# Multi-block transformer forward pass ending in a top-2 mixture of experts

A Trainium2 kernel in Tile, and a series of changes to it. Each change is traced through the code, then its result is given.

The kernel runs 256 tokens of width 1024 through convolution, attention and feed-forward blocks and ends in `moe`. `Stream` loads weight chunks through `nc.sync` into `raw` and `more` tiles and splits most of them into high and low parts in `whi` and `wlo`, and TensorE multiplies each pair with three matmuls. `moe` loops over eight experts; `scatter` adds one expert's result to the four `xt` tiles while the next expert runs, and `overflow` repeats the experts inside an `If` for tokens beyond `NCAP` = 128. Buffers are slots shared by tag: 26 for `pair` in `pp`, eight for `row` in `rp`, five `mm` and three `aux` PSUM banks, and a `late` pool that takes the place of `more`. The framework derives all semaphores from who writes and reads each tile, and it schedules an `If` as one unit into which no outside instruction is mixed.

## The inputs

The reference program's inputs, by name, type and shape:

~~~text
x: float32 [1, 256, 1024]
positions: int32 [1, 256]
norm1_g: float32 [1, 1024]
w_in: float32 [1, 1024, 3744]
conv_dw_w: float32 [1, 31, 512]
conv_dw_b: float32 [1, 512]
conv_ln_g: float32 [1, 512]
conv_ln_b: float32 [1, 512]
w_conv_out: float32 [1, 512, 1024]
b_conv_out: float32 [1, 1024]
q_norm_g: float32 [1, 384]
w_uq: float32 [1, 384, 768]
kv_norm_g: float32 [1, 256]
w_ukv: float32 [1, 256, 1024]
w_mla_out: float32 [1, 512, 1024]
w_out: float32 [1, 1024, 1024]
norm2_g: float32 [1, 1024]
w_ffn_up: float32 [1, 1024, 5632]
ffn_dw_w: float32 [1, 3, 5632]
ffn_dw_b: float32 [1, 5632]
w_ffn_down: float32 [1, 2816, 1024]
norm_f_g: float32 [1024]
rel_bias_2: float32 [32, 16]
ev_norm_mix_2: float32 [1, 1024]
ev_w_in_2: float32 [1, 1024, 2048]
ev_pool_w_2: float32 [1, 4, 128, 128]
ev_pool_scale_2: float32 [1, 512]
ev_conv_w_2: float32 [1, 3, 512]
ev_w_out_2: float32 [1, 1024, 1024]
ev_norm_ffn_2: float32 [1, 1024]
ev_ffn_gate_2: float32 [1, 1024, 2816]
ev_ffn_up_2: float32 [1, 1024, 2816]
ev_ffn_down_2: float32 [1, 2816, 1024]
od_norm_mix_2: float32 [1, 1024]
od_w_qkv_2: float32 [1, 1024, 1280]
od_b_qkv_2: float32 [1, 1280]
od_sinks_2: float32 [1, 16]
od_w_o_2: float32 [1, 1024, 1024]
od_b_o_2: float32 [1, 1024]
od_norm_ffn_2: float32 [1, 1024]
od_router_2: float32 [1, 1024, 8]
od_exp_gate_2: float32 [1, 8, 1024, 3584]
od_exp_up_2: float32 [1, 8, 1024, 3584]
od_exp_down_2: float32 [1, 8, 3584, 1024]
final_norm_2: float32 [1024]
~~~

## The kernel

This version passes the check below. Parts that the changes do not touch are left out, as marked.

~~~python
import math
from collections import deque
from contextlib import ExitStack
import numpy as np
import concourse.bass as bass
import concourse.bacc as bacc
import concourse.tile as tile
from concourse import mybir
from concourse.bass_utils import run_bass_kernel_spmd
F32 = mybir.dt.float32
F32R = mybir.dt.float32r
I32 = mybir.dt.int32
AF = mybir.ActivationFunctionType
ALU = mybir.AluOpType
AX = mybir.AxisListType
PSUM = bass.MemoryType.PSUM
T = 256
D = 1024
KD = 8
FF = 2816
KF = 22
FE = 3584
NE = 8
H1 = 8
EPS = 1e-6
BAND = 384
TWO_PI = 6.283185307179586
C1 = 6.28125
C2 = 0.0019350051879882812
C3 = TWO_PI - C1 - C2
NCAP = 128
EARLY = 0
MANUAL = False
N_MORE = 5
LEAD0 = 8
LEAD1 = 13
N_HALF = 5
AHEAD = 3
NBG = 5
PG = 8
HASTE = 300
CONV_FIRST = 15
BRIEF = {"late_xe", "late_h", "late_ht", "late_o", "hl", "bias", "xqh", "xql", "K", "Q", "gate", "V", "P", "cy", "csq"}
PLAIN = {("conv_in", 0), ("conv_in", 1)} | {("gates", i) for i in range(PG)}
N_MM = 5
N_RAW = 6
N_PAIR = 26
def _tiles(w, cols, k0=0, kn=None):
    kt = w.shape[0] // 128
    kn = kt if kn is None else kn
    v = w.reshape(kt, 128, w.shape[1])[k0:k0 + kn][:, :, cols]
    return np.ascontiguousarray(v.transpose(1, 0, 2)).reshape(128, -1)
def _span(a, n):
    return np.arange(a, a + n)
def _perm_heads():
    return np.concatenate([np.concatenate([_span(64 * i, 64), _span(64 * (8 + i), 64)]) for i in range(8)])
def _dense_chunks():
    out = []
    def full(name, tag, k, starts, n=256):
        for s in starts:
            out.append((name, tag, _span(s, n), 0, k))
    for a in (0, 512, 256, 768):
        full("w_in", "conv_in", 8, [a])
# ... lines 64 to 67 left out
    for i in range(3):
        out.append(("w_in", "lat", qkv[256 * i:256 * i + 256], 0, 8))
    full("w_in", "gates", 8, [1696 + 256 * i for i in range(EARLY)])
    for half in range(2):
        cols = []
        for h in range(4 * half, 4 * half + 4):
            b = 96 * h
            cols += [_span(b, 96), _span(b + 80, 16), _span(b + 64, 16)]
        out.append(("w_uq", "uq", np.concatenate(cols), 0, 3))
    kn = np.concatenate([_span(128 * h, 64) for h in range(8)])
    vn = kn + 64
    out.append(("w_ukv", "ukv", np.concatenate([kn, vn]), 0, 2))
    full("w_in", "gates", 8, [1696 + 256 * i for i in range(EARLY, 8)])
    full("w_conv_out", "conv_out", 4, [0, 512], 512)
# ... lines 82 to 85 left out
    def down(name, tag):
        for c in range(4):
            for k0, kn in ((0, 8), (8, 8), (16, 6)):
                out.append((name, tag, _span(256 * c, 256), k0, kn))
    down("w_ffn_down", "down1")
    full("ev_w_in_2", "ev_in", 8, [0, 256, 1024, 1536, 1280, 1792, 512, 768])
# ... lines 92 to 95 left out
    down("ev_ffn_down_2", "down2")
    out.append(("od_w_qkv_2", "kv", _span(1024, 256), 0, 8))
    q = _perm_heads()
    for i in range(4):
        out.append(("od_w_qkv_2", "q", q[256 * i:256 * i + 256], 0, 8))
    full("od_w_o_2", "od_out", 8, [0, 256, 512, 768])
    return out
CHUNKS = _dense_chunks()
SIZES = [len(c[2]) * c[4] for c in CHUNKS]
STARTS = np.concatenate([[0], np.cumsum(SIZES)]).astype(np.int64) * 128
_VECS = [
# ... lines 107 to 109 left out
    ("ev_conv_w_2", 12), ("ev_norm_ffn_2", 8), ("od_norm_mix_2", 8), ("b_q", 8), ("b_kv", 2),
    ("od_b_o_2", 8), ("od_norm_ffn_2", 8), ("od_router_2", 64), ("trig", 3), ("count", 64),
]
POFF = {}
NP = 0
# ... lines 115 to 117 left out
def _vec(a):
    a = np.asarray(a)
    a = a.reshape(-1, a.shape[-1])
    r, c = a.shape
    return np.ascontiguousarray(a.reshape(r, c // 128, 128).transpose(2, 1, 0)).reshape(128, -1)
def _trig_columns():
    inv = (1.0 / (np.float32(10000.0) ** (np.arange(0, 32, 2, dtype=np.float32) / np.float32(32)))).astype(np.float32)
    p = np.arange(128)
    freq = inv[p % 16]
    turn = np.where(p < 96, 0.25, np.where(p < 112, 0.5, 0.0)).astype(np.float32)
    phase = (turn.astype(np.float64) * TWO_PI).astype(np.float32)
    return np.stack([freq, turn, phase], 1).astype(np.float32)
def _counts():
    t = np.arange(16, dtype=np.float32) + 1
    rows = [np.float32(1.0) / np.minimum(t, np.float32(w)) for w in (2, 4, 8, 16)]
    return np.broadcast_to(np.concatenate(rows).astype(np.float32), (128, 64))
def _buckets():
    nb, ex = 16, 8
    rel = np.arange(BAND) - 255
    n = np.abs(rel)
    nf = np.maximum(n, 1).astype(np.float32)
    large = ex + (np.log(nf / np.float32(ex)) / np.float32(math.log(128 / ex)) * np.float32(nb - ex)).astype(np.int32)
    large = np.minimum(large, nb - 1)
    b = np.where(rel > 0, nb, 0) + np.where(n < ex, n, large)
    return (np.arange(32)[:, None] == b[None, :]).astype(np.float32)
def _at(j, part):
    if part == 4:
        return 6 * j + 8 if j < 6 else 40
    return part + (6 * j - 2 if j else 0)
def _square_consts():
    i = np.eye(128, dtype=np.float32)
    u = np.triu(np.ones((128, 128), np.float32), 1)
    j = np.broadcast_to(np.arange(128, dtype=np.float32), (128, 128))
    return np.concatenate([i, u, j], 1)
# ... lines 152 to 187 left out
class Stream:
    def __init__(self, k, srcs, plain):
        self.k, self.srcs, self.plain, self.wide, self.lead = k, srcs, plain, None, LEAD0
        self.loaded = self.split = self.used = 0
        self.halves = [(i, q) for i, (_, n) in enumerate(srcs) for q in range(1 if i in plain else -(-n // 1024))]
        self.raw, self.parts = {}, {}
    def load(self, upto):
        nc = self.k.nc
        while self.loaded < min(upto, len(self.srcs)):
            i = self.loaded
            ap, n = self.srcs[i]
            more = self.wide is not None and (i - self.wide) % (N_RAW + N_MORE) < N_MORE
            t = (self.k.more if more else self.k.raw).tile([128, 2048], F32, name="raw")
            nc.sync.dma_start(t[:, :n], ap)
            self.raw[i] = t
            self.loaded += 1
    def halve(self):
# ... lines 205 to 213 left out
        hi = self.k.whi.tile([128, 1024], F32R, name="whi")
        lo = self.k.wlo.tile([128, 1024], F32R, name="wlo")
# ... lines 216 to 218 left out
        self.parts.setdefault(i, []).append((hi, lo, n))
    def next(self, kn, held=0):
        i = self.used
        self.load(i + self.lead)
        while self.split < len(self.halves) and (self.halves[self.split][0] <= i or self.ahead(i) < min(AHEAD, N_HALF - 2 - held)):
            self.halve()
        self.used += 1
        cols = self.srcs[i][1] // kn
        out = []
        for hi, lo, n in self.parts.pop(i):
            out += [(hi[:, c:c + cols], lo if lo is None else lo[:, c:c + cols]) for c in range(0, n, cols)]
        return out
    def ahead(self, i):
        return sum(len(v) for j, v in self.parts.items() if j > i)
class Act:
    def __init__(self, tiles):
        self.p = tiles
    def __getitem__(self, i):
        return self.p[i // 2][:, i % 2]
class Body:
    def __init__(self, tc, ctx, aps, dbg=None, stop=None):
        self.tc, self.nc, self.ctx, self.a, self.dbg_aps, self.stop = tc, tc.nc, ctx, aps, dbg or {}, stop
        self.bg = deque()
    def dbg(self, name, act, n=128):
        if name in self.dbg_aps:
            for i, t in enumerate(act.p):
                t = t if t.dtype == F32 else t.bitcast(F32)
                self.nc.gpsimd.dma_start(self.dbg_aps[name][:n, 2 * i:2 * i + 2], t[:n])
    def par(self, name, i=0, n=1):
        s, _ = POFF[name]
        return self.vecs[:, s + i:s + i + n]
    def pair(self, name, dt=F32, shape=(128, 2, 256)):
        return (self.bp if name in BRIEF and self.bp else self.pp).tile(list(shape), dt, name=name, tag="pair")
    def act(self, name, n, dt=F32):
        return Act([self.pair(name, dt) for _ in range(n // 2)])
    def parts(self, name, n=8):
        return self.act(name + "h", n, F32R), self.act(name + "l", n, F32R)
    def row(self, name, shape=(128, 256), dt=F32):
        return self.rp.tile(list(shape), dt, name=name, tag="row")
    def small(self, name, n):
        return self.sm.tile([128, n], F32, name=name, tag=f"s{n}")
    def bank(self, shape=(128, 2, 256), name="mm", bufs=N_MM):
        return self.ps.tile(list(shape), F32, name=name, bufs=bufs)
    def aux(self, shape=(128, 2, 256)):
        return self.bank(shape, "aux", 8 - N_MM)
    def run_bg(self, n=1):
        for _ in range(n):
            while self.bg:
                g = self.bg[0]
                if next(g, "end") == "end":
                    self.bg.popleft()
                    continue
                self.bg.rotate(-1)
                break
    def drain_bg(self):
        while self.bg:
            self.run_bg()
    def mm(self, out, a, b, start, stop):
        self.nc.tensor.matmul(out, a, b, start=start, stop=stop, skip_group_check=True)
    def next(self, kn, held=0):
        self.w = self.st.next(kn, held)
    def mm3(self, ps, kn, nf, x, k0=0, first=True, last=True, c0=0):
        for k, (hi, lo) in enumerate(self.w):
            xh, xl = (None, None) if lo is None else (x[0][k0 + k], x[1][k0 + k])
            for f in range(nf):
                cs = slice(c0 + 128 * f, c0 + 128 * f + 128)
                if lo is None:
                    self.mm(ps[:, f], hi[:, cs], x[2][k0 + k], first and k == 0 and f == 0, last and k == kn - 1)
                    continue
                self.mm(ps[:, f], hi[:, cs], xh, first and k == 0 and f == 0, False)
                self.mm(ps[:, f], hi[:, cs], xl, False, False)
                self.mm(ps[:, f], lo[:, cs], xh, False, last and k == kn - 1)
    def dense(self, x, kn=8, c0=0, new=True, k0=0):
        if new:
            self.next(kn)
        ps = self.bank()
        self.mm3(ps, kn, 2, x, k0, c0=c0)
        return ps
    def halve(self, h, l, src, scale=None):
        nc = self.nc
        if scale is None:
            nc.scalar.activation(h, src, AF.Copy)
            nc.vector.tensor_sub(l, src, h.bitcast(F32))
        else:
            nc.scalar.activation(h, src, AF.Identity, scale=scale)
            nc.vector.scalar_tensor_tensor(l, src, scale, h.bitcast(F32), op0=ALU.mult, op1=ALU.subtract)
    def halve_scaled(self, dst, j, src, name):
        for f in range(2):
            self.halve(dst[0][2 * j + f], dst[1][2 * j + f], src[:, f], self.par(name, 2 * j + f))
    def stat(self):
        return {"acc": self.pair("acc"), "n": 0}
    def stat_add(self, s, v):
        nc = self.nc
        if s["n"] == 0:
            nc.scalar.activation(s["acc"], v, AF.Square)
        else:
            sq = self.pair("sq")
            nc.scalar.activation(sq, v, AF.Square)
            nc.vector.tensor_add(s["acc"], s["acc"], sq)
        s["n"] += 1
    def total(self, tiles):
        ps = self.aux()
        for i, t in enumerate(tiles):
            self.mm(ps[:, 0], self.ones, t, i == 0, i == len(tiles) - 1)
        return ps[:, 0]
    def inv_rms(self, name, ps, n):
        r = self.row(name)
        self.nc.scalar.activation(r, ps, AF.Sqrt, scale=1.0 / n, bias=self.eps)
        self.nc.vector.reciprocal(r, r)
        return r
    def stat_rms(self, name, s, n=D):
        return self.inv_rms(name, self.total([s["acc"][:, 0], s["acc"][:, 1]]), n)
    def both(self, t):
        return t[:, None, :].to_broadcast([128, 2, 256])
    def body(self):
        tc, nc, ctx, a = self.tc, self.nc, self.ctx, self.a
        self.n_raw = N_RAW
        pool = lambda n, b, **kw: ctx.enter_context(tc.tile_pool(name=n, bufs=b, **kw))
# ... lines 337 to 340 left out
        self.bp = self.brief.enter_context(tc.tile_pool(name="bp", bufs=4 * N_MORE))
# ... lines 342 to 354 left out
        self.vecs = self.cp.tile([128, NP], F32, name="vecs")
# ... lines 356 to 358 left out
        self.sq = self.cp.tile([128, 384], F32, name="squares")
        nc.gpsimd.dma_start(self.sq, a["squares"])
        self.ident, self.upper, self.iota = (self.sq[:, 128 * i:128 * i + 128] for i in range(3))
        self.ones = self.cp.tile([128, 128], F32, name="ones")
        nc.vector.memset(self.ones, 1.0)
        self.eps = self.cp.tile([128, 1], F32, name="eps")
        nc.vector.memset(self.eps, EPS)
        self.st.load(3)
        self.identr = self.cp.tile([128, 128], F32R, name="identr")
# ... lines 368 to 405 left out
    def block1(self):
        nc = self.nc
        u = self.cp.tile([128, 4, 286], F32, name="wide")
# ... lines 409 to 447 left out
        self.gate_i = 0
        def gate():
            p = self.dense(self.xn)
            nc.scalar.activation(gates.p[self.gate_i], p, AF.Copy)
            self.gate_i += 1
            self.run_bg(NBG)
# ... lines 454 to 472 left out
        V = []
# ... lines 474 to 514 left out
        self.dbg("x1", self.x)
    def project(self, y, gname, bias=None):
        s, xn = self.stat(), self.parts("xn")
        for j in range(4):
            self.residual(j, self.dense(y), s, xn, gname, bias)
        self.rstd, self.xn = self.stat_rms("rstd", s), xn
    def residual(self, j, ps, s, xn, gname, bias=None):
        nc = self.nc
        x = self.x.p[j]
        if bias is None:
            nc.vector.tensor_add(x, ps, x)
        else:
            for f in range(2):
                nc.vector.scalar_tensor_tensor(x[:, f], ps[:, f], self.par(bias, 2 * j + f), x[:, f],
                                               op0=ALU.add, op1=ALU.add)
        self.stat_add(s, x)
        if xn is not None:
            self.halve_scaled(xn, j, x, gname)
# ... lines 533 to 563 left out
    def mla(self, V, o):
        nc = self.nc
        scale = 96.0 ** -0.5
        P, PT = {}, {}
# ... lines 568 to 583 left out
        def turn(h):
            ps = self.aux()
            for k in range(2):
                for q in range(2):
                    nc.tensor.transpose(ps[:, k, 128 * q:128 * q + 128], P[h][:, q, 128 * k:128 * k + 128], self.ident)
            t = self.pair("PT")
            nc.scalar.activation(t, ps, AF.Copy)
            PT[h] = t
# ... lines 592 to 608 left out
    def ffn_mul(self, g, u):
        h, l = self.pair("hh", F32R), self.pair("hl", F32R)
        self.nc.vector.tensor_mul(g, g, u)
        self.halve(h, l, g)
        self.hid[0].p.append(h)
        self.hid[1].p.append(l)
    def down(self, done):
        for j in range(4):
            ps = self.bank()
            for k0, kn in ((0, 8), (8, 8), (16, 6)):
                self.next(kn)
                self.mm3(ps, kn, 2, self.hid, k0, k0 == 0, k0 == 16)
            done(j, ps)
# ... lines 622 to 645 left out
        def done(j, ps):
            self.residual(j, ps, s, None, None)
            for f in (2 * j, 2 * j + 1):
                nc.scalar.activation(x2[f], self.x[f], AF.Identity, scale=self.par("norm_f_g", f))
            self.halve_scaled(xn, j, x2.p[j], "ev_norm_mix_2")
            self.stat_add(s2, x2.p[j])
# ... lines 652 to 662 left out
    def even(self):
        nc = self.nc
        rb = self.both(self.rstd)
        pw = self.pair("poolw", shape=(128, 4, 128))
        nc.gpsimd.dma_start(pw, self.a["pool_w"].rearrange("p (g c) -> p g c", g=4))
        u = self.wide
        nc.gpsimd.memset(u[:, :, :16], 0.0)
        ping = [self.cp.tile([128, 272], F32, name=f"ping{i}") for i in range(2)]
        for b in ping:
            nc.gpsimd.memset(b[:, :16], 0.0)
        y = self.parts("y")
        for i in range(2):
            p = self.dense(self.xn)
            nc.vector.tensor_mul(u[:, 2 * i:2 * i + 2, 16:272], p, rb)
        def pool():
            for g in range(4):
                ug = u[:, g, :272]
                for n in range(g + 1):
                    src, d = (ping[(n + 1) % 2] if n else ug), ping[n % 2]
                    nc.vector.tensor_add(d[:, 16:], src[:, 16:], src[:, 16 - (1 << n):272 - (1 << n)])
                yield
                t = self.row("pl")
                nc.vector.scalar_tensor_tensor(t, d[:, 16:], 0.5 ** (g + 1), ug[:, 16:],
                                               op0=ALU.mult, op1=ALU.subtract)
                nc.vector.tensor_mul(t[:, :16], d[:, 16:32], self.par("count", 16 * g, 16))
                nc.vector.tensor_sub(t[:, :16], t[:, :16], ug[:, 16:32])
                yield
                ps = self.aux()
                self.mm(ps[:, 0], pw[:, g], t, True, True)
                self.halve(y[0][g], y[1][g], ps[:, 0], self.par("ev_pool_scale_2", g))
                yield
        self.bg.append(pool())
        self.bias_table()
        cs = []
        for i in range(2):
            z, t, c = self.pair("z"), self.pair("t"), self.pair("c")
# ... lines 699 to 702 left out
            for f in range(2):
                w = lambda j: self.par("ev_conv_w_2", 3 * (2 * i + f) + j)
                nc.scalar.activation(c[:, f], z[:, f], AF.Identity, scale=w(2))
                nc.vector.scalar_tensor_tensor(c[:, f, 1:], z[:, f, :255], w(1), c[:, f, 1:], op0=ALU.mult, op1=ALU.add)
                nc.vector.scalar_tensor_tensor(c[:, f, 2:], z[:, f, :254], w(0), c[:, f, 2:], op0=ALU.mult, op1=ALU.add)
            cs.append(c)
            self.run_bg(2)
        for i in range(2):
            t = self.pair("t")
            nc.vector.tensor_mul(t, self.dense(self.xn), rb)
            nc.vector.tensor_mul(t, t, cs[i])
            self.halve(y[0].p[2 + i], y[1].p[2 + i], t)
            self.run_bg(2)
# ... lines 716 to 734 left out
    def bias_table(self):
        nc = self.nc
        oh, rb = self.pair("buckets", shape=(32, BAND)), self.row("relb", (32, 16))
        nc.gpsimd.dma_start(oh, self.a["buckets"])
        nc.gpsimd.dma_start(rb, self.a["rel_bias"])
        ps = self.aux((128, BAND))
        self.mm(ps[:16], rb, oh, True, True)
        t = self.pair("band", shape=(16, BAND))
        nc.scalar.activation(t, ps[:16], AF.Copy)
        self.skew = self.dram.tile([16, 128 * BAND], F32, name="skew")
        nc.gpsimd.dma_start(self.skew.rearrange("h (q r) -> h q r", q=128),
                            t[:, None, :].to_broadcast([16, 128, BAND]))
    def bias_load(self):
        nc = self.nc
        self.bias = Act([self.pair("bias") for _ in range(8)])
        for i, t in enumerate(self.bias.p):
            src = bass.AP(tensor=self.skew.tensor, offset=self.skew.offset + 2 * i * 128 * BAND + 127,
                          ap=[[BAND - 1, 128], [128 * BAND, 2], [1, 256]])
            nc.gpsimd.dma_start(t, src)
            nc.gpsimd.memset(t[:64, :, 192:], -1e30)
            nc.gpsimd.memset(t[64:, :, :64], -1e30)
    def odd(self):
        nc = self.nc
        rb = self.both(self.rstd)
        self.sinks = self.small("sinks", 16)
        nc.gpsimd.dma_start(self.sinks, self.a["sinks"].partition_broadcast(128).rearrange("p a t -> p (a t)"))
        gw = self.pair("gw", shape=(128, 8, 8))
        nc.vector.tensor_mul(gw, self.par("od_router_2", 0, 64).rearrange("p (k e) -> p k e", e=NE),
                             self.par("od_norm_ffn_2", 0, 8)[:, :, None].to_broadcast([128, 8, 8]))
        kv, z = self.pair("kv"), self.pair("z")
        nc.vector.tensor_mul(z, self.dense(self.xn), rb)
        for f in range(2):
            nc.scalar.activation(kv[:, f], z[:, f], AF.Identity, bias=self.par("b_kv", f))
        ps = self.aux((128, 2, 128))
        for b in range(2):
            nc.tensor.transpose(ps[:, b], kv[:, 1, 128 * b:128 * b + 128], self.ident)
        V = self.row("V2", (128, 2, 128))
        nc.scalar.activation(V, ps, AF.Copy)
        o = self.parts("o")
        stages = [self.attend(i, kv, V, o) for i in range(8)]
        self.Q = Act([])
        live = []
        def step():
            for g in live[::-1]:
                if next(g, "end") == "end":
                    live.remove(g)
        for j in range(4):
            p, z, q = self.dense(self.xn), self.pair("z"), self.pair("q")
            nc.vector.tensor_mul(z, p, rb)
            for f in range(2):
                nc.scalar.activation(q[:, f], z[:, f], AF.Identity, bias=self.par("b_q", 2 * j + f))
            self.Q.p.append(q)
            for i in (2 * j, 2 * j + 1):
                live.append(stages[i])
                step()
        while live:
            step()
        self.brief.close()
        self.bp = None
        self.brief = ExitStack()
        self.more = self.brief.enter_context(self.tc.tile_pool(name="more", bufs=N_MORE, reuse_waits="tile"))
        self.st.wide, self.st.lead = self.st.loaded, LEAD1
        s = self.stat()
        self.x0 = [[self.pair("x0", shape=(128, 512)) for _ in range(2)] for _ in range(2)]
        self.xt = [[self.pair("xt", shape=(128, 512)) for _ in range(2)] for _ in range(2)]
        self.low = self.small("low", 8)
        nc.vector.tensor_scalar(self.low, self.iota[:, :NE], -8.0, None, op0=ALU.add)
        lg = self.aux((128, 2, 8))
        self.ex = {}
        for j in range(4):
            ps = self.dense(o)
            with self.tc.high_priority(offset=HASTE):
                x = self.x.p[j]
                for f in range(2):
                    nc.vector.scalar_tensor_tensor(x[:, f], ps[:, f], self.par("od_b_o_2", 2 * j + f), x[:, f],
                                                   op0=ALU.add, op1=ALU.add)
                for f in range(2):
                    for b in range(2):
                        self.mm(lg[:, b], x[:, f, 128 * b:128 * b + 128], gw[:, 2 * j + f], j + f + b == 0, j + f == 4)
# ... lines 814 to 817 left out
                if j == 3:
                    place = self.rank(lg)
                cs = slice(256 * (j % 2), 256 * (j % 2) + 256)
                for b in range(2):
                    nc.scalar.activation(self.x0[b][j // 2][:, cs], ps[:, b], AF.Copy)
                if j == 3:
                    place()
                    S = self.slots(0)
                    xe = self.feats(0, S)
        for x in self.x.p:
            self.stat_add(s, x)
        self.dbg("x5", self.x)
        self.weigh(s)
        self.weights(0, S, xe)
    def attend(self, i, kv, V, o):
        nc = self.nc
        s1, s0 = self.pair("s1"), self.row("s0", (128, 2, 128))
        for g in range(2):
            h, r = 8 * g + i, slice(64 * g, 64 * g + 64)
            ps = self.aux((128, BAND))
            self.mm(ps[:, :256], self.Q[i][r, 128:], kv[r, 0], True, True)
            self.mm(ps[:, 256:], self.Q[i][r, :128], kv[r, 0, :128], True, True)
            nc.vector.scalar_tensor_tensor(s1[:, g], ps[:, :256], 0.125, self.bias[h], op0=ALU.mult, op1=ALU.add)
            nc.vector.scalar_tensor_tensor(s0[:, g], ps[:, 256:], 0.125, self.bias[h][:, 128:], op0=ALU.mult, op1=ALU.add)
        m = self.small("m", 16)
        mx, nm, sm, se = (m[:, 4 * n:4 * n + 4].rearrange("p (b g) -> p b g", b=2) for n in range(4))
# ... lines 844 to 849 left out
        for b, s in ((0, s0), (1, s1)):
            for g in range(2):
                nc.scalar.activation(s[:, g], s[:, g], AF.Exp, bias=nm[:, b, g:g + 1], accum_out=sm[:, b, g:g + 1])
        nc.scalar.activation(se, se, AF.Exp)
        nc.vector.tensor_add(sm, sm, se)
# ... lines 855 to 860 left out
        for g in range(2):
            ps = self.aux((128, BAND))
            for n, t in enumerate((s0[:, g], s1[:, g, :128], s1[:, g, 128:])):
                nc.tensor.transpose(ps[:, 128 * n:128 * n + 128], t, self.ident)
            pt.append(self.pair("pt", shape=(128, BAND)))
            nc.scalar.activation(pt[g], ps, AF.Copy)
        yield
        ps = self.aux((128, 256))
        for g in range(2):
            r = slice(64 * g, 64 * g + 64)
            self.mm(ps[r], V[:, 0, r], pt[g][:, :256], True, False)
            self.mm(ps[r, 128:], V[:, 1, r], pt[g][:, 256:], False, True)
        self.halve(o[0][i], o[1][i], ps)
    def rank(self, lg):
        nc = self.nc
        sm = lambda n: self.cp.tile([128, 2, NE], F32, name=n)
        l, c, sel = sm("l"), sm("c"), sm("sel")
        oh1, oh2 = self.oh = sm("oh1"), sm("oh2")
        m = self.tops = self.cp.tile([128, 5, 2], F32, name="tops")
        up = lambda t: t[:, :, None].to_broadcast([128, 2, NE])
        io = self.iota[:, None, :NE].to_broadcast([128, 2, NE])
        low = self.low[:, None, :].to_broadcast([128, 2, NE])
        nc.vector.tensor_copy(l, lg)
        def top(oh, mx, at):
            nc.vector.tensor_reduce(mx, l, axis=AX.X, op=ALU.max)
            nc.vector.tensor_tensor(c, l, up(mx), op=ALU.is_equal)
            nc.vector.scalar_tensor_tensor(c, c, -8.0, io, op0=ALU.mult, op1=ALU.add)
            nc.vector.tensor_reduce(at, c, axis=AX.X, op=ALU.min)
            nc.vector.tensor_tensor(oh, low, up(at), op=ALU.is_equal)
# ... lines 890 to 893 left out
        pc = self.aux((128, 3, NE))
        self.mm(pc[:, 0], self.upper, sel[:, 0], True, True)
        self.mm(pc[:, 1], self.upper, sel[:, 1], True, False)
        self.mm(pc[:, 1], self.ones, sel[:, 0], False, True)
        self.place = sm("place")
        def place():
            nc.vector.scalar_tensor_tensor(self.place, pc[:, :2], 1.0, sel, op0=ALU.add, op1=ALU.mult)
            nc.vector.tensor_scalar(self.place, self.place, -1.0, None, op0=ALU.add)
            self.sel = sel
        return place
    def weigh(self, s):
# ... lines 905 to 912 left out
        rs = self.small("rs", 2)
        nc.scalar.activation(rs, ps[:, :, 0], AF.Sqrt, scale=1.0 / D, bias=self.eps)
        nc.vector.reciprocal(rs, rs)
        w1, w2 = m[:, 3], m[:, 4]
# ... lines 917 to 922 left out
        self.scal = self.cp.tile([128, 2, NE, 2], F32, name="scal")
# ... lines 924 to 927 left out
    def slots(self, e):
        S = self.row("S", (128, 2, NCAP))
        for b in range(2):
            self.nc.vector.tensor_scalar(S[:, b], self.iota, self.place[:, b, e:e + 1], None, op0=ALU.is_equal)
        return S
    def weights(self, e, S, xe):
        nc = self.nc
        S_t = self.row("St", (128, T), F32R)
        ps = self.aux((128, 258))
        for b in range(2):
            self.mm(ps[:, 256:], S[:, b], self.scal[:, b, e], b == 0, b == 1)
        for b in range(2):
            nc.tensor.transpose(ps[:, 128 * b:128 * b + 128], S[:, b], self.ident)
        cs = self.small("cs", 2)
        nc.vector.tensor_copy(cs, ps[:, 256:])
        nc.scalar.activation(S_t, ps[:, :256], AF.Copy)
        self.ex[e] = {"St": S_t, "cw": cs[:, 0:1], "rs": cs[:, 1:2], "x": xe}
    def feats(self, e, S):
        xe = [[self.pair("xe" + n, F32R, (128, 4, NCAP)) for _ in range(2)] for n in "hl"]
        for i in range(4):
            ps = self.aux((128, 2, NCAP))
            h, ks = i // 2, (2 * i % 4, 2 * i % 4 + 1)
            for k in ks:
                for b in range(2):
                    self.mm(ps[:, k % 2], self.x0[b][h][:, 128 * k:128 * k + 128], S[:, b], b == 0, b == 1)
            for k in ks:
                self.halve(xe[0][h][:, k], xe[1][h][:, k], ps[:, k % 2], self.par("od_norm_ffn_2", 4 * h + k))
        return xe
    def gather(self, e):
        S = self.slots(e)
        yield
        xe = self.feats(e, S)
        yield
        self.weights(e, S, xe)
    def wide_mm(self, ps, x):
        for h in range(2):
            self.next(4)
            for k, (hi, lo) in enumerate(self.w):
                xh, xl = x[0][h][:, k], x[1][h][:, k]
                self.mm(ps, xh, hi, h + k == 0, False)
                self.mm(ps, xl, hi, False, False)
                self.mm(ps, xh, lo, False, h + k == 4)
    def expert(self, e, before):
        nc = self.nc
        x = self.ex[e]
        out = [self.bank((128, 512)) for _ in range(2)]
        def turn(h):
            ps = self.aux((128, 4, NCAP))
            for k in range(4):
                nc.tensor.transpose(ps[:, k], h[:, 128 * k:128 * k + 128], self.ident)
            t = [self.pair("ht" + n, F32R, (128, 4, NCAP)) for n in "hl"]
            self.halve(t[0], t[1], ps)
            return t
        def down(j, t):
            ws = []
            for n in range(2):
                self.next(2, 2 * n if j == 6 else 0)
                ws += self.w
                if j < 6:
                    for c in range(2):
                        half(j, t, ws, c, (2 * n, 2 * n + 1))
            if j == 6:
                for c in range(2):
                    half(j, t, ws, c, range(4))
        def half(j, t, ws, c, fs):
            cs = slice(512 * c, 512 * c + 512)
            for f in fs:
                hh, hl, (hi, lo) = t[0][:, f], t[1][:, f], ws[f]
                self.mm(out[c], hh, hi[:, cs], j + f == 0, False)
                self.mm(out[c], hl, hi[:, cs], False, False)
                self.mm(out[c], hh, lo[:, cs], False, j == 6 and f == 3)
        h = None
        for j in range(8):
            if j < 7:
                g = self.bank((128, 512))
                self.wide_mm(g, x["x"])
            if j == 0:
                before()
            if h is not None:
                t = turn(h)
            if j < 7:
                u = self.bank((128, 512))
                self.wide_mm(u, x["x"])
                h = self.pair("h", shape=(128, 512))
                nc.scalar.activation(h, g, AF.Silu, scale=x["rs"])
                nc.vector.scalar_tensor_tensor(h, u, x["rs"], h, op0=ALU.mult, op1=ALU.mult)
            if j:
                down(j - 1, t)
            self.run_bg()
        o = []
        for c in range(2):
            o.append([self.pair("o" + n, F32R, (128, 512)) for n in "hl"])
            self.halve(o[c][0], o[c][1], out[c], x["cw"])
        return x["St"], o, e == 0
    def scatter(self, S_t, o, first, after=lambda b, c: None):
        for c in range(2):
            for b in range(2):
                ps = self.aux((128, 512))
                st = S_t[:, 128 * b:128 * b + 128]
                self.mm(ps, st, o[c][0], True, False)
                self.mm(ps, st, o[c][1], False, True)
                self.nc.vector.tensor_add(self.xt[b][c], ps, (self.x0 if first else self.xt)[b][c])
                after(b, c)
    def count(self):
        nc = self.nc
        pc = self.aux((128, NE))
        for b in range(2):
            self.mm(pc, self.ones, self.sel[:, b], b == 0, b == 1)
        most, top = self.small("most", 1), self.cp.tile([128, 1], I32, name="topi")
        nc.vector.tensor_reduce(most, pc, axis=AX.X, op=ALU.max)
        nc.vector.tensor_copy(top, most)
        self.late = self.cp.tile([128, 2, NE], F32, name="late")
        nc.vector.tensor_scalar(self.late, self.place, -float(NCAP), None, op0=ALU.add)
        self.most = nc.values_load(top[0:1, 0:1], min_val=0, max_val=T,
                                   skip_runtime_bounds_check_because="a count of tokens")
    def overflow(self):
        self.brief.close()
        self.bp = self.ctx.enter_context(self.tc.tile_pool(name="late", bufs=4 * N_MORE, reuse_waits="tile"))
        with self.tc.If(self.most > NCAP):
            last = None
            for e in range(NE):
                last = self.late_expert(e, last)
    def late_expert(self, e, last):
        nc = self.nc
        we = self.a["w_exp"]
        def chunk(i, k):
            t = self.raw.tile([128, 2048], F32, name="raw")
            nc.sync.dma_start(t, we[e, i])
            return t.rearrange("p (k c) -> p k c", k=k)
        S, S_t = self.row("S", (128, 2, NCAP)), self.row("St", (128, T))
        with self.tc.issue_after(last.ins) if last else ExitStack():
            for b in range(2):
                nc.vector.tensor_scalar(S[:, b], self.iota, self.late[:, b, e:e + 1], None, op0=ALU.is_equal)
        ps = self.aux((128, 258))
        for b in range(2):
            nc.tensor.transpose(ps[:, 128 * b:128 * b + 128], S[:, b], self.ident)
        for b in range(2):
            self.mm(ps[:, 256:], S[:, b], self.scal[:, b, e], b == 0, b == 1)
        nc.scalar.activation(S_t, ps[:, :256], AF.Copy)
        cs = self.small("cs", 2)
        nc.vector.tensor_copy(cs, ps[:, 256:])
        xe = []
        for h in range(2):
            ps = self.aux((128, 4, NCAP))
            xe.append(self.pair("late_xe", shape=(128, 4, NCAP)))
            for k in range(4):
                for b in range(2):
                    self.mm(ps[:, k], self.x0[b][h][:, 128 * k:128 * k + 128], S[:, b], b == 0, b == 1)
                nc.scalar.activation(xe[h][:, k], ps[:, k], AF.Identity, scale=self.par("od_norm_ffn_2", 4 * h + k))
        out = [self.bank((128, 512)) for _ in range(2)]
        for j in range(7):
            gu = []
            for part in range(2):
                ps = self.bank((128, 512))
                for h in range(2):
                    w = chunk(_at(j, 2 * part) + h, 4)
                    for k in range(4):
                        self.mm(ps, xe[h][:, k], w[:, k], h + k == 0, h + k == 4)
                gu.append(ps)
            t = self.pair("late_h", shape=(128, 512))
            nc.scalar.activation(t, gu[0], AF.Silu, scale=cs[:, 1:2])
            nc.vector.scalar_tensor_tensor(t, gu[1], cs[:, 1:2], t, op0=ALU.mult, op1=ALU.mult)
            ps = self.aux((128, 4, NCAP))
            for k in range(4):
                nc.tensor.transpose(ps[:, k], t[:, 128 * k:128 * k + 128], self.ident)
            ht = self.pair("late_ht", shape=(128, 4, NCAP))
            nc.scalar.activation(ht, ps, AF.Copy)
            for f in range(4):
                if f % 2 == 0:
                    w = chunk(_at(j, 4) + f // 2, 2)
                for c in range(2):
                    self.mm(out[c], ht[:, f], w[:, f % 2, 512 * c:512 * c + 512], j + f == 0, j + f == 9)
        for c in range(2):
            o = self.pair("late_o", shape=(128, 512))
            nc.scalar.activation(o, out[c], AF.Copy, scale=cs[:, 0:1])
            for b in range(2):
                py = self.aux((128, 512))
                self.mm(py, S_t[:, 128 * b:128 * b + 128], o, True, True)
                last = nc.vector.tensor_add(self.xt[b][c], py, self.xt[b][c])
        return last
    def moe(self):
        nc = self.nc
        last = None
        for e in range(NE):
            if e + 1 < NE:
                self.bg.append(self.gather(e + 1))
            if e == 99:
                self.count()
            last_out = last
            last = self.expert(e, lambda: last_out and self.scatter(*last_out))
            self.drain_bg()
        fin = [self.pair("final", shape=(128, 512)) for _ in range(2)]
        for c in range(2):
            nc.gpsimd.dma_start(fin[c], self.a["final"][:, 512 * c:512 * c + 512].partition_broadcast(128)
                                .rearrange("p a t -> p (a t)"))
        ss, y = self.small("ss", 4), {}
        def after(b, c):
            sq = self.pair("sq", shape=(128, 512))
            nc.scalar.activation(sq, self.xt[b][c], AF.Square, accum_out=ss[:, 2 * b + c:2 * b + c + 1])
            y[b, c] = self.pair("y", shape=(128, 512))
            nc.vector.tensor_mul(y[b, c], self.xt[b][c], fin[c])
        self.scatter(*last)
        self.count()
        self.overflow()
        for b in range(2):
            for c in range(2): after(b,c)
        r = self.small("r", 2)
        v = ss.rearrange("p (b c) -> p b c", c=2)
        nc.vector.tensor_add(r, v[:, :, 0], v[:, :, 1])
        nc.scalar.activation(r, r, AF.Sqrt, scale=1.0 / D, bias=self.eps)
        nc.vector.reciprocal(r, r)
        for b in range(2):
            for c in range(2):
                t = y[b, c]
                if c:
                    nc.scalar.activation(t, t, AF.Copy, scale=r[:, b:b + 1])
                else:
                    nc.vector.tensor_scalar(t, t, r[:, b:b + 1], None, op0=ALU.mult)
                (nc.scalar if c else nc.sync).dma_start(
                    self.a["out"][0, 128 * b:128 * b + 128, 512 * c:512 * c + 512], t)
def _program(tc, aps, dbg=None, stop=None):
    with ExitStack() as ctx:
        Body(tc, ctx, aps, dbg, stop).body()
def kernel(**inputs):
    arrays = _layout(inputs)
    nc = bacc.Bacc("TRN2", target_bir_lowering=False, num_devices=1)
    aps = {n: nc.dram_tensor(n, v.shape, mybir.dt.from_np(v.dtype), kind="ExternalInput").ap()
           for n, v in arrays.items()}
    aps["out"] = nc.dram_tensor("out", (1, T, D), F32, kind="ExternalOutput").ap()
    with tile.TileContext(nc) as tc:
        _program(tc, aps)
    r = run_bass_kernel_spmd(nc, [arrays], core_ids=[0])
    return r.results[0]["out"]
~~~

## The check

Each version is built for the chip and then run in the instruction-level simulator with its race detector on. The run must end, and the outputs must be finite and agree with the reference within bounds. A version can fail by a data race (a PSUM bank conflict among them), a semaphore race, a deadlock, NaN or inf, wrong values, a read of memory that it has not written, or a refusal by the build. The simulator fills memory that was never written with NaN and refuses most reads of bytes that still belong to an earlier tile. Tile gives a tile its slot at its first write; tiles of one tag take their slots in the order in which the code first writes them, while other ready work may be reordered; a deadlock over slots is found when the kernel is built.

## Change 1, to the kernel above

~~~diff
--- before.py
+++ after.py
@@ -40,7 +40,7 @@
 PG = 8
 HASTE = 300
 CONV_FIRST = 15
-BRIEF = {"late_xe", "late_h", "late_ht", "late_o", "hl", "bias", "xqh", "xql", "K", "Q", "gate", "V", "P", "cy", "csq"}
+BRIEF = {"late_S", "late_St", "late_xe", "late_h", "late_ht", "late_o", "hl", "bias", "xqh", "xql", "K", "Q", "gate", "V", "P", "cy", "csq"}
 PLAIN = {("conv_in", 0), ("conv_in", 1)} | {("gates", i) for i in range(PG)}
 N_MM = 5
 N_RAW = 6
@@ -981,12 +981,12 @@
         def down(j, t):
             ws = []
             for n in range(2):
-                self.next(2, 2 * n if j == 6 else 0)
+                self.next(2, 2 * n if j + e == 13 else 0)
                 ws += self.w
-                if j < 6:
+                if j + e < 13:
                     for c in range(2):
                         half(j, t, ws, c, (2 * n, 2 * n + 1))
-            if j == 6:
+            if j + e == 13:
                 for c in range(2):
                     half(j, t, ws, c, range(4))
         def half(j, t, ws, c, fs):
@@ -1054,7 +1054,7 @@
             t = self.raw.tile([128, 2048], F32, name="raw")
             nc.sync.dma_start(t, we[e, i])
             return t.rearrange("p (k c) -> p k c", k=k)
-        S, S_t = self.row("S", (128, 2, NCAP)), self.row("St", (128, T))
+        S, S_t = self.pair("late_S", shape=(128, 2, NCAP)), self.pair("late_St", shape=(128, T))
         with self.tc.issue_after(last.ins) if last else ExitStack():
             for b in range(2):
                 nc.vector.tensor_scalar(S[:, b], self.iota, self.late[:, b, e:e + 1], None, op0=ALU.is_equal)
@@ -1111,7 +1111,7 @@
         for e in range(NE):
             if e + 1 < NE:
                 self.bg.append(self.gather(e + 1))
-            if e == 99:
+            if e == 1:
                 self.count()
             last_out = last
             last = self.expert(e, lambda: last_out and self.scatter(*last_out))
@@ -1120,17 +1120,14 @@
         for c in range(2):
             nc.gpsimd.dma_start(fin[c], self.a["final"][:, 512 * c:512 * c + 512].partition_broadcast(128)
                                 .rearrange("p a t -> p (a t)"))
+        self.overflow()
         ss, y = self.small("ss", 4), {}
         def after(b, c):
             sq = self.pair("sq", shape=(128, 512))
             nc.scalar.activation(sq, self.xt[b][c], AF.Square, accum_out=ss[:, 2 * b + c:2 * b + c + 1])
             y[b, c] = self.pair("y", shape=(128, 512))
             nc.vector.tensor_mul(y[b, c], self.xt[b][c], fin[c])
-        self.scatter(*last)
-        self.count()
-        self.overflow()
-        for b in range(2):
-            for c in range(2): after(b,c)
+        self.scatter(*last, after)
         r = self.small("r", 2)
         v = ss.rearrange("p (b c) -> p b c", c=2)
         nc.vector.tensor_add(r, v[:, :, 0], v[:, :, 1])
~~~

The change calls `count()` at `e == 1`, runs `overflow()` before the last `scatter`, takes the late `S` and `S_t` from the late pool, and keeps the deferred `half` order for the last expert alone. Two things are to be checked: whether `whi` and `wlo` slots suffice for each `down` with its new `held` value, and whether the last expert's `o` and `St` stay intact across the `If`.

Each 2048-column chunk splits into two parts, and `next` splits ahead while `self.ahead(i) < min(AHEAD, N_HALF - 2 - held)`. With `held` 0 that is two current parts and three ahead, `N_HALF` = 5. Where `j + e < 13`, the `half` calls on the first chunk stand before the second `next`, so a new split replaces parts whose matmuls are already printed. Only `j` 6 of expert 7 gives 13; at its second `next` `held` is 2, and two held, two current and at most one ahead make at most five.

`last` holds expert 7's `St`, one row slot, and four `o` tiles in `pp`. All six late names are in `BRIEF`, and `overflow` sets `self.bp` to the `late` pool, so the `If` asks for no row slot and no `pp` slot. One late expert writes 2 + 2 + 14 + 2 = 20 tiles into `4 * N_MORE` = 20 slots that have no other holder.

`St` and `o` therefore keep their slots until `scatter`, whose additions to `xt` follow the late ones. `after` reads each `xt[b][c]` behind its last addition.

Verdict: it passes the check.

Result: the version passed the check.

## Change 2, to the kernel above

~~~diff
--- before.py
+++ after.py
@@ -1103,22 +1103,19 @@
             for b in range(2):
                 py = self.aux((128, 512))
                 self.mm(py, S_t[:, 128 * b:128 * b + 128], o, True, True)
-                last = nc.vector.tensor_add(self.xt[b][c], py, self.xt[b][c])
-        return last
+                nc.vector.tensor_add(self.xt[b][c], py, self.xt[b][c])
     def moe(self):
         nc = self.nc
         last = None
         for e in range(NE):
             if e + 1 < NE:
                 self.bg.append(self.gather(e + 1))
-            if e == 99:
-                self.count()
             last_out = last
             last = self.expert(e, lambda: last_out and self.scatter(*last_out))
             self.drain_bg()
         fin = [self.pair("final", shape=(128, 512)) for _ in range(2)]
         for c in range(2):
-            nc.gpsimd.dma_start(fin[c], self.a["final"][:, 512 * c:512 * c + 512].partition_broadcast(128)
+            nc.sync.dma_start(fin[c], self.a["final"][:, 512 * c:512 * c + 512].partition_broadcast(128)
                                 .rearrange("p a t -> p (a t)"))
         ss, y = self.small("ss", 4), {}
         def after(b, c):
~~~

The change stops `late_expert` returning its last `tensor_add`, removes the `e == 99` call of `count()`, and issues the `final` loads from `nc.sync`. Two things are to be checked: whether the late experts' `S` writes get row slots in a workable order when `issue_after` is never entered, and whether each `fin` load lands before `after` reads it.

`S` of a late expert is written from `self.iota` and `self.late`, so it needs nothing of the expert before. Row tiles are first written in code order: `S`, `S_t`, then the next `S`. The next `S_t` needs a `ps` of the aux tag, which stands behind the four `py` of the current expert, so at most four row tiles are live. `self.scatter(*last)` stands before `overflow()`, so expert 7's `St` has been read and all eight slots are free at entry. No older row tile waits for a newer one, with or without `issue_after`.

The `final` loads are printed behind every `next`, hence behind every stream load on `nc.sync`. Their pair slots come from tiles whose readers are fed by those earlier loads. `after` is called behind `overflow()`, and its `tensor_mul` depends on the load of `fin[c]`. The Trainium skill, page "DMA: Bandwidth & Descriptors", states that only the full count of 16 means all data has landed, and the multiply waits for that count.

Verdict: it passes the check.

Result: the version passed the check.

## Change 3, on top of change 2

~~~diff
--- before.py
+++ after.py
@@ -40,7 +40,7 @@
 PG = 8
 HASTE = 300
 CONV_FIRST = 15
-BRIEF = {"late_xe", "late_h", "late_ht", "late_o", "hl", "bias", "xqh", "xql", "K", "Q", "gate", "V", "P", "cy", "csq"}
+BRIEF = {"hl", "bias", "xqh", "xql", "K", "Q", "gate", "V", "P", "cy", "csq"}
 PLAIN = {("conv_in", 0), ("conv_in", 1)} | {("gates", i) for i in range(PG)}
 N_MM = 5
 N_RAW = 6
@@ -754,7 +754,7 @@
             nc.gpsimd.memset(t[:64, :, 192:], -1e30)
             nc.gpsimd.memset(t[64:, :, :64], -1e30)
     def odd(self):
-        nc = self.nc
+        nc, ctx = self.nc, self.ctx
         rb = self.both(self.rstd)
         self.sinks = self.small("sinks", 16)
         nc.gpsimd.dma_start(self.sinks, self.a["sinks"].partition_broadcast(128).rearrange("p a t -> p (a t)"))
@@ -791,8 +791,7 @@
             step()
         self.brief.close()
         self.bp = None
-        self.brief = ExitStack()
-        self.more = self.brief.enter_context(self.tc.tile_pool(name="more", bufs=N_MORE, reuse_waits="tile"))
+        self.more = ctx.enter_context(self.tc.tile_pool(name="more", bufs=N_MORE, reuse_waits="tile"))
         self.st.wide, self.st.lead = self.st.loaded, LEAD1
         s = self.stat()
         self.x0 = [[self.pair("x0", shape=(128, 512)) for _ in range(2)] for _ in range(2)]
@@ -1041,13 +1040,10 @@
         self.most = nc.values_load(top[0:1, 0:1], min_val=0, max_val=T,
                                    skip_runtime_bounds_check_because="a count of tokens")
     def overflow(self):
-        self.brief.close()
-        self.bp = self.ctx.enter_context(self.tc.tile_pool(name="late", bufs=4 * N_MORE, reuse_waits="tile"))
         with self.tc.If(self.most > NCAP):
-            last = None
             for e in range(NE):
-                last = self.late_expert(e, last)
-    def late_expert(self, e, last):
+                self.late_expert(e, self.late)
+    def late_expert(self, e, late):
         nc = self.nc
         we = self.a["w_exp"]
         def chunk(i, k):
@@ -1055,9 +1051,8 @@
             nc.sync.dma_start(t, we[e, i])
             return t.rearrange("p (k c) -> p k c", k=k)
         S, S_t = self.row("S", (128, 2, NCAP)), self.row("St", (128, T))
-        with self.tc.issue_after(last.ins) if last else ExitStack():
-            for b in range(2):
-                nc.vector.tensor_scalar(S[:, b], self.iota, self.late[:, b, e:e + 1], None, op0=ALU.is_equal)
+        for b in range(2):
+            nc.vector.tensor_scalar(S[:, b], self.iota, late[:, b, e:e + 1], None, op0=ALU.is_equal)
         ps = self.aux((128, 258))
         for b in range(2):
             nc.tensor.transpose(ps[:, 128 * b:128 * b + 128], S[:, b], self.ident)
@@ -1069,12 +1064,12 @@
         xe = []
         for h in range(2):
             ps = self.aux((128, 4, NCAP))
-            xe.append(self.pair("late_xe", shape=(128, 4, NCAP)))
+            xe.append(self.pair("xe", shape=(128, 4, NCAP)))
             for k in range(4):
                 for b in range(2):
                     self.mm(ps[:, k], self.x0[b][h][:, 128 * k:128 * k + 128], S[:, b], b == 0, b == 1)
                 nc.scalar.activation(xe[h][:, k], ps[:, k], AF.Identity, scale=self.par("od_norm_ffn_2", 4 * h + k))
-        out = [self.bank((128, 512)) for _ in range(2)]
+        ht = []
         for j in range(7):
             gu = []
             for part in range(2):
@@ -1084,22 +1079,23 @@
                     for k in range(4):
                         self.mm(ps, xe[h][:, k], w[:, k], h + k == 0, h + k == 4)
                 gu.append(ps)
-            t = self.pair("late_h", shape=(128, 512))
+            t = self.pair("h", shape=(128, 512))
             nc.scalar.activation(t, gu[0], AF.Silu, scale=cs[:, 1:2])
             nc.vector.scalar_tensor_tensor(t, gu[1], cs[:, 1:2], t, op0=ALU.mult, op1=ALU.mult)
             ps = self.aux((128, 4, NCAP))
             for k in range(4):
                 nc.tensor.transpose(ps[:, k], t[:, 128 * k:128 * k + 128], self.ident)
-            ht = self.pair("late_ht", shape=(128, 4, NCAP))
-            nc.scalar.activation(ht, ps, AF.Copy)
-            for f in range(4):
-                if f % 2 == 0:
-                    w = chunk(_at(j, 4) + f // 2, 2)
-                for c in range(2):
-                    self.mm(out[c], ht[:, f], w[:, f % 2, 512 * c:512 * c + 512], j + f == 0, j + f == 9)
+            ht.append(self.pair("ht", shape=(128, 4, NCAP)))
+            nc.scalar.activation(ht[j], ps, AF.Copy)
+        ps = [self.bank((128, 512)) for _ in range(2)]
+        for f in range(28):
+            if f % 2 == 0:
+                w = chunk(_at(f // 4, 4) + f // 2 % 2, 2)
+            for c in range(2):
+                self.mm(ps[c], ht[f // 4][:, f % 4], w[:, f % 2, 512 * c:512 * c + 512], f == 0, f == 27)
         for c in range(2):
-            o = self.pair("late_o", shape=(128, 512))
-            nc.scalar.activation(o, out[c], AF.Copy, scale=cs[:, 0:1])
+            o = self.pair("o", shape=(128, 512))
+            nc.scalar.activation(o, ps[c], AF.Copy, scale=cs[:, 0:1])
             for b in range(2):
                 py = self.aux((128, 512))
                 self.mm(py, S_t[:, 128 * b:128 * b + 128], o, True, True)
@@ -1110,24 +1106,23 @@
         for e in range(NE):
             if e + 1 < NE:
                 self.bg.append(self.gather(e + 1))
+            if e == 1:
+                self.count()
             last_out = last
             last = self.expert(e, lambda: last_out and self.scatter(*last_out))
             self.drain_bg()
         fin = [self.pair("final", shape=(128, 512)) for _ in range(2)]
         for c in range(2):
-            nc.sync.dma_start(fin[c], self.a["final"][:, 512 * c:512 * c + 512].partition_broadcast(128)
+            nc.gpsimd.dma_start(fin[c], self.a["final"][:, 512 * c:512 * c + 512].partition_broadcast(128)
                                 .rearrange("p a t -> p (a t)"))
+        self.overflow()
         ss, y = self.small("ss", 4), {}
         def after(b, c):
             sq = self.pair("sq", shape=(128, 512))
             nc.scalar.activation(sq, self.xt[b][c], AF.Square, accum_out=ss[:, 2 * b + c:2 * b + c + 1])
             y[b, c] = self.pair("y", shape=(128, 512))
             nc.vector.tensor_mul(y[b, c], self.xt[b][c], fin[c])
-        self.scatter(*last)
-        self.count()
-        self.overflow()
-        for b in range(2):
-            for c in range(2): after(b,c)
+        self.scatter(*last, after)
         r = self.small("r", 2)
         v = ss.rearrange("p (b c) -> p b c", c=2)
         nc.vector.tensor_add(r, v[:, :, 0], v[:, :, 1])
~~~

The change drops the late pool, keeps seven `ht` tiles per late expert, calls `count()` at `e == 1`, and runs `overflow()` before the last `scatter`. Two things are to be checked: whether the `pair` slots hold `x0`, `xt`, `fin`, the pending `o`, `xe` and all `ht` together, and whether the row slots serve every late `S` and `S_t` while the last expert's `St` is pending.

`pp` has 26 pair slots. At `overflow()`, `x0` and `xt` hold eight, `fin` two, and expert 7's `o` four, because `self.scatter(*last, after)` stands behind the block. The body's experts each write two `xe`, seven `h`, seven `ht` and two `o`, and they run through the 18 slots that the operands `x0` and `xt` leave. Six of those are held by `fin` and `o` until after the block, so twelve are free, which may be too few as well. The row tag is met before it, because the body's first write is to `S`.

Eight calls write sixteen row tiles, `S` and `S_t`, which run through all eight row slots. The `If` is one unit, so all eight must be free at entry. Expert 7's `St` holds one, which leaves seven.

`St` is read by `self.mm(ps, st, o[c][0], True, False)` in the last `scatter`. That `ps` is an aux tile printed behind the block's aux tiles, and one tag is first written in code order. The block waits for `St`, `St` for `scatter`, and `scatter` for the block.

Verdict: it deadlocks.

Result: the version deadlocked.

~~~text
DeadlockException: Deadlock detected!
Tile S_17016 (needed by I-17015, BassTileConditionalBlock from kernel.py::1043) is waiting for a slot of tag 'row' of pool 'rp' (bufs=8); only 1 of that tag's slots is held (by St_15345), but this control-flow block can't start until as many are free as its body uses.
If the tiles on a line above must be live at the same time, raise bufs= for their tag or give some of them another tag.
  line 1149, in kernel: with tile.TileContext(nc) as tc:
~~~

## Change 4, to the kernel above

~~~diff
--- before.py
+++ after.py
@@ -1111,7 +1111,7 @@
         for e in range(NE):
             if e + 1 < NE:
                 self.bg.append(self.gather(e + 1))
-            if e == 99:
+            if e == 1:
                 self.count()
             last_out = last
             last = self.expert(e, lambda: last_out and self.scatter(*last_out))
@@ -1127,7 +1127,6 @@
             y[b, c] = self.pair("y", shape=(128, 512))
             nc.vector.tensor_mul(y[b, c], self.xt[b][c], fin[c])
         self.scatter(*last)
-        self.count()
         self.overflow()
         for b in range(2):
             for c in range(2): after(b,c)
~~~

The change calls `count()` before the second expert instead of after the last `scatter`, leaving `overflow()` where it was. Two things are to be checked: whether `self.sel` and `self.place` are final when `count()` reads them at `e == 1`, and whether `self.most` and `self.late` keep their values until the `If` and `late_expert` use them.

`odd` calls `place()` at `j == 3`; it writes `self.place` with two VectorE instructions and binds `self.sel`. The end of `odd` then fills `self.ex[0]` through `weights`, and `moe` starts its first expert from that entry. `slots` takes `self.place` only as a scalar operand. So `count` at `e == 1` reads finished tiles, and its two matmuls with `self.ones` sum the 256 tokens per expert, starting at `b == 0` and stopping at `b == 1`.

`topi` and `late` are tiles of `cp`. Between `count` and the `If` run `expert` with the stream, `scatter`, and `gather` with `slots`, `feats` and `weights`. They take pair, row, small and stream tiles and PSUM banks, and none from `cp`, so neither slot is asked for again. `self.most` is bound once, to the value that `values_load` takes from `top[0:1, 0:1]`, and the `If` compares that value.

`overflow()` still stands behind `self.scatter(*last)`. Expert 7's `St` has then been read, and the body's row tiles find all eight slots free.

Verdict: it passes the check.

Result: the version passed the check.

## Change 5, on top of change 4

~~~diff
--- before.py
+++ after.py
@@ -1118,18 +1118,16 @@
             self.drain_bg()
         fin = [self.pair("final", shape=(128, 512)) for _ in range(2)]
         for c in range(2):
-            nc.gpsimd.dma_start(fin[c], self.a["final"][:, 512 * c:512 * c + 512].partition_broadcast(128)
+            nc.sync.dma_start(fin[c], self.a["final"][:, 512 * c:512 * c + 512].partition_broadcast(128)
                                 .rearrange("p a t -> p (a t)"))
+        self.overflow()
         ss, y = self.small("ss", 4), {}
         def after(b, c):
             sq = self.pair("sq", shape=(128, 512))
             nc.scalar.activation(sq, self.xt[b][c], AF.Square, accum_out=ss[:, 2 * b + c:2 * b + c + 1])
             y[b, c] = self.pair("y", shape=(128, 512))
             nc.vector.tensor_mul(y[b, c], self.xt[b][c], fin[c])
-        self.scatter(*last)
-        self.overflow()
-        for b in range(2):
-            for c in range(2): after(b,c)
+        self.scatter(*last, after)
         r = self.small("r", 2)
         v = ss.rearrange("p (b c) -> p b c", c=2)
         nc.vector.tensor_add(r, v[:, :, 0], v[:, :, 1])
~~~

The change runs `overflow()` before the last `scatter`, passes `after` to that `scatter`, and issues the `final` loads from `nc.sync`. Two things are to be checked: whether the row slots serve each `S` and `S_t` of `late_expert` while the last expert's `St` awaits its `scatter`, and whether `xt` holds every contribution when `after` reads it.

`late_expert` writes one `S` and one `S_t` per call, both of the tag `row`: sixteen tiles in the body, which run through all eight slots. `issue_after` keeps few of them live at a time, but the `If` is scheduled as one unit, so every slot that the body passes through must be free at entry. Expert 7's `St` holds one, and seven are free.

`St` is read by `self.mm(ps, st, o[c][0], True, False)` and its partner in the last `scatter`, now printed behind `overflow()`. Their `ps` is an aux tile, and the block's own aux tiles stand before it; tiles of one tag are first written in code order, so these matmuls cannot go ahead of the block. The block waits for the eighth slot, the slot for `scatter`, and `scatter` for the block.

`xt` is in order: the scatters of experts 0 to 6, then the late additions, then each `tensor_add` of the last `scatter` directly before `after(b, c)`. The late pair tiles lie in the `late` pool, so the block lacks no pair slot.

Verdict: it deadlocks.

Result: the version deadlocked.

~~~text
DeadlockException: Deadlock detected!
Tile S_17020 (needed by I-17019, BassTileConditionalBlock from kernel.py::1046) is waiting for a slot of tag 'row' of pool 'rp' (bufs=8); only 1 of that tag's slots is held (by St_15345), but this control-flow block can't start until as many are free as its body uses.
If the tiles on a line above must be live at the same time, raise bufs= for their tag or give some of them another tag.
  line 1154, in kernel: with tile.TileContext(nc) as tc:
~~~

## Change 6, on top of change 1

~~~diff
--- before.py
+++ after.py
@@ -981,12 +981,12 @@
         def down(j, t):
             ws = []
             for n in range(2):
-                self.next(2, 2 * n if j + e == 13 else 0)
+                self.next(2, 2 * n if j == 6 else 0)
                 ws += self.w
-                if j + e < 13:
+                if j < 6:
                     for c in range(2):
                         half(j, t, ws, c, (2 * n, 2 * n + 1))
-            if j + e == 13:
+            if j == 6:
                 for c in range(2):
                     half(j, t, ws, c, range(4))
         def half(j, t, ws, c, fs):
~~~

The change makes `down` hold back its `half` calls at `j == 6` for every expert, where it did so only for the last one. Two things are to be checked: whether `whi` and `wlo` have slots for the held `ws` and for what `next` splits ahead, and whether each `out[c]` gets all its matmuls with the start and stop flags in the right places.

A chunk gives two parts, and `next` may hold `min(AHEAD, N_HALF - 2 - held)` parts ahead. At `j == 6` the first `next` has `held` 0: two current and at most three ahead, five in all. Of the three, two belong to the second chunk and one to the chunk behind it. The second `next` has `held` 2, so its limit is min(3, 1) = 1; for experts 0 to 6 one part is already ahead, and nothing more is split. Two held, two current and one ahead make `N_HALF` = 5; behind expert 7 no chunk is left to split. The 24 matmuls that read the four entries of `ws` are printed before the following `next`, so each later split takes a slot whose readers stand before it.

Each `out[c]` is `(128, 512)` fp32, a whole 2 KiB bank. The Trainium skill, page "PSUM — Partial Sum Buffer", states that a start clears bits in its own bank only, so the two sums do not disturb each other. `j + f == 0` starts each bank once. At `j == 6`, each bank runs `f` 0 to 3, and `j == 6 and f == 3` stops it on the last `lo` matmul: 84 per bank.

Verdict: it passes the check.

Result: the version passed the check.
